# A change to a kernel

A Trainium2 kernel in raw Bass. Each change is traced through the code before it is run; then its result is given, and at the end why.

## The inputs

From the reference program:

~~~python
D_MODEL = 1024
BATCH = 1
SEQ = 256
DEPTH = 2
MEM_LEN = 256
HEAD_DIM = 64
EPS = 1e-6
A_WIDTH = D_MODEL // 2
A_HEADS = A_WIDTH // HEAD_DIM
MOBA_BLOCK = 256
MOBA_TOPK = 3
MOBA_QCHUNK = 64
B_HEADS = 4
B_VW = D_MODEL // 4
B_DV = B_VW // B_HEADS
B_DK = B_DV // 2
B_KW = B_HEADS * B_DK
GATE_RANK = 16
GATE_TEMP = 16.0
GLA_CHUNK = 64
M_WIDTH = D_MODEL // 4
M_HEADS = 4
M_DH = M_WIDTH // M_HEADS
IN_SPLITS = (A_WIDTH, A_WIDTH, A_WIDTH, A_WIDTH,
             B_KW, B_KW, B_VW, B_VW, GATE_RANK,
             M_WIDTH, M_WIDTH)
IN_PROJ = sum(IN_SPLITS)
DEPTH_2 = 1
HG_HEADS = 8
HG_KDIM = 128
HG_VDIM = 128
HG_CHUNK = 64
HG_WIDTH_K = HG_HEADS * HG_KDIM
HG_WIDTH_V = HG_HEADS * HG_VDIM
MLA_HEADS = 8
MLA_Q_RANK = 384
MLA_KV_RANK = 256
MLA_NOPE = 128
MLA_ROPE = 64
MLA_VDIM = 128
MLA_QK_DIM = MLA_NOPE + MLA_ROPE
ROPE_THETA = 10000.0
Q_BLOCK = 128
N_BRANCH = 2
IN_COLS = sum(IN_SPLITS_2)
N_GROUPS = 8
EXPERTS_PER_GROUP = 8
TOP_K_IN_GROUP = 2
EXPERT_FF = 512
def setup_inputs(seed=0):
    out = dict(first_inputs(seed))
    for name, value in second_inputs(seed + 1).items():
        if name != "x":
            out[name + "_2"] = value
    return out
def setup_inputs(seed=0):
    import zlib
    import numpy as np
    out = dict(_drawn_inputs(seed))
    spreads = {}
    factors = {'g_pre': 4.266,
     'g_q_moba': 3.509,
     'g_k_moba': 7.122,
     'g_gla_out': 5.162,
     'g_mem': 8.0,
     'g_q_mem': 8.0,
     'g_k_mem': 7.326,
     'attn_norm_w_2': 3.013,
     'hg_out_norm_w_2': 21.8,
     'mla_q_norm_w_2': 8.0,
     'mla_kv_norm_w_2': 8.0,
     'router_group_b_2': 32.232,
     'router_expert_b_2': 46.352,
     'final_norm_w_2': 8.084,
     'hg_lower_bound_2': 4.0,
     'ffn_norm_w_2': 8.0,
     'router_group_w_2': 4.666,
     'router_expert_w_2': 4.92,
     'expert_w1_2': 4.604,
     'expert_w3_2': 4.298,
     'expert_w2_2': 4.328}
    for name, (base, spread) in spreads.items():
        noise = np.random.default_rng([zlib.crc32(name.encode()), seed]).standard_normal(out[name].shape)
        drawn = base * np.exp(spread * noise) if base else spread * noise
        out[name] = __import__('jax').numpy.asarray(drawn.astype(out[name].dtype))
    for name, factor in factors.items():
        out[name] = (out[name] * factor).astype(out[name].dtype)
    return out
~~~

## The kernel

This version passes the check below. Parts that the changes do not touch are left out, as marked.

~~~python
from collections import deque
from contextlib import ExitStack, nullcontext
import concourse.bass as bass
from concourse import mybir
F32 = mybir.dt.float32
I32 = mybir.dt.int32
F32R = mybir.dt.float32r
ALU = mybir.AluOpType
ACTF = mybir.ActivationFunctionType
AXX = mybir.AxisListType.X
D = 1024
NE = 64
# ... lines 13 to 25 left out
for _n, _w in [("ident", 128), ("U", 512), ("UX", 256), ("MB", 128), ("Dm", 384), ("CM", 384), ("Lt", 128),
# ... lines 27 to 68 left out
    def at(self, *name):
        return (None, 0) if self.dry else self.value[name]
# ... lines 71 to 77 left out
    def wait_ge(self, sem, value):
        if sem is not None and self.met.get(sem.name, 0) < value:
            self.met[sem.name] = value
            self.e.wait_ge(sem, value)
# ... lines 82 to 93 left out
class Plan:
    def __init__(self):
        self.steps, self.pool, self.filled, self.turns = [], deque(range(8)), [0] * 8, {}
# ... lines 97 to 99 left out
    def get(self):
        b = self.pool.popleft()
        self.filled[b] += 1
        return b, self.filled[b]
    def put(self, *banks):
        self.pool.extend(b for b, _ in banks)
# ... lines 106 to 143 left out
def order_of_work(uses):
# ... lines 145 to 223 left out
        B = get()
# ... lines 225 to 227 left out
    def step(*what, banks=(), buffers=()):
        def one():
            add(*what)
            put(*banks)
# ... lines 232 to 248 left out
        through = set()
# ... lines 250 to 353 left out
    def layer(l):
# ... lines 355 to 423 left out
        def outs():
# ... lines 425 to 430 left out
            for h, k in [(h, k) for ks in BY_TURN for h in range(2) for k in ks]:
# ... lines 432 to 435 left out
                if k == 3:
                    add("residual", l, h, bs[h])
# ... lines 438 to 457 left out
        B = get()
# ... lines 459 to 617 left out
        live, before = [], None
# ... lines 619 to 675 left out
    def ends():
# ... lines 677 to 689 left out
        add("residual", 2, 0, bs)
# ... lines 691 to 705 left out
        add("residual", 2, 1, bs)
        A, B = get(), get()
# ... lines 708 to 717 left out
def program(nc, A, out, cap=CAP):
    with ExitStack() as ctx:
        def sem(n):
            return ctx.enter_context(nc.semaphore(n))
# ... lines 722 to 731 left out
        banks = [ctx.enter_context(nc.psum_tensor(f"ps{i}", [128, 512], F32)) for i in range(8)]
        def ps(B):
            return banks[B[0]]
# ... lines 735 to 743 left out
        xk = oG
# ... lines 745 to 846 left out
        ident = c("ident")
# ... lines 848 to 855 left out
        pe_moe, pe_x = sem("pe_moe"), sem("pe_x")
# ... lines 857 to 861 left out
        dve_route, dve_moe = sem("dve_route"), sem("dve_moe")
        fp_x, fv_x, fp_up, fp_turn, fp_down, fa_silu, fa_norm, fv_hid, fv_turned, fv_sum, fv_norm, fv_out, f_out = (
            sem(n) for n in ("fp_x", "fv_x", "fp_up", "fp_turn", "fp_down", "fa_silu", "fa_norm", "fv_hid", "fv_turned", "fv_sum", "fv_norm",
                             "fv_out", "f_out"))
        uses = streams(A)
        plan = order_of_work(uses)
        book = Book()
        mark, at, ever = book.mark, book.at, book.ever
        NU = len(uses)
        def slot_of(u):
            s = 6 if u == NU - 1 else u % 2
            return slots[s][:, 0:uses[u][2] * uses[u][3]].rearrange("p (k n) -> p k n", k=uses[u][2])
        def columns(u, k, half):
            plane = slot_of(u)[:, k, :]
            if uses[u][0] == "fold":
                return in_runs(plane, 8)[:, :, 4 * half:4 * half + 4]
            return plane if half is None else plane[:, 512 * half:512 * half + 512]
        def landed(u, k=0):
            if u == 0:
                return s_first[k // 4], 16
            if u == NU - 1:
                return s_w[6], 16
            return s_w[u % 2], 16 * ((u + 1) // 2)
        RING = [7, 8, 1 - NU % 2, 4, NU % 2, 6, 2, 3, 5]
        NR = len(RING)
        EARLY = [len(range(2, NU - 1, 2)), len(range(1, NU - 1, 2)), 0, 0, 0, 0, 1, 0, 0]
        def expert_slot(m):
            k = 8 if m % 3 < 2 else 4
            return slots[RING[m % NR]].rearrange("p (k n) -> p k n", k=k)
        def expert_landed(m):
            s = RING[m % NR]
            return s_w[s], 16 * (EARLY[s] + m // NR + 1)
        def operand(lhs, k):
            if lhs[0] == "o":
                hi, lo = os_[k // 4]
                return hi[:, k % 4, :], lo[:, k % 4, :], ("T", lhs, k // 2 * 2)
            hi, lo = {"h": hr, "om": hr, "m": mTr, "oa": oar, "y": oar}[lhs[0]]
            return hi[:, k, :], lo[:, k, :], ("T", {"h": lhs[-1], "m": "mem"}.get(lhs[0], lhs[0]), k // 2 * 2)
        def turned(n, k2):
            pair = slice(k2, k2 + 2)
            if n in (0, 1, 2):
                return x, p(("gpre0", "gpre1", "gattn")[n])[:, pair], hr[0][:, pair, :], hr[1][:, pair, :]
            if n == "mem":
                return memx, None, mTr[0][:, pair, :], mTr[1][:, pair, :]
            if n == "oa":
                return oG, p("ghg")[:, pair], oar[0][:, pair, :], oar[1][:, pair, :]
            if n == "om":
                return om, None, hr[0][:, pair, :], hr[1][:, pair, :]
            if n == "y":
                return y, None, oar[0][:, pair, :], oar[1][:, pair, :]
            hi, lo = os_[k2 // 4]
            g = p(f"ggla{n[1]}")[:, 4:6] if k2 == 4 else None
            return oG, g, hi[:, k2 % 4:k2 % 4 + 2, :], lo[:, k2 % 4:k2 % 4 + 2, :]
        def in_runs(ap, n):
            return ap.rearrange("p (c k) -> p c k", k=n)
        def by_place(ap, n):
            return ap.rearrange("p (c k) -> p k c", k=n)
        ring = mem(184, 3072)
        SEGS = {"mem": [(0, 0, 256), (1, 256, 256)], "moba": [(0, 0, 128), (1, 128, 256)], "mla": [(0, 0, 128), (1, 128, 256)]}
        HEADS = {"mem": 4, "moba": 8, "mla": 8}
        BEFORE = {("moba", 0): ("mem", 0), ("mem", 1): ("moba", 0), ("moba", 1): ("mem", 1)}
        def place(a, i, what):
            wid = 512 if a[0] == "mem" else 384
            nS, nP = (0, 3) if a[0] == "mem" else (2, 4)
            j = {"S": i % 2, "P": nS + i % nP, "T": nS + nP + i % 2}[what]
            return ring[:, j * wid:j * wid + wid], nP
        def stats(i):
            return asm[:, i % 8 * 4:i % 8 * 4 + 2], asm[:, i % 8 * 4 + 2:i % 8 * 4 + 4]
        HEADWISE = {"qm": (4, 256), "mk": (4, 256), "q": (8, 512), "k": (8, 512)}
        def linear(l):
            return attb, EXb, KXb, QXb
# ... lines 933 to 939 stand in the diff
                b, n = B
                w.wait_ge(*ever("outA", b, n - 1))
                w.wait_ge(*ever("outV", b, n - 1))
            def turns(B, src, n, names):
                for j in range(n):
                    i = e.transpose(ps(B)[:, j * 128:j * 128 + 128], src[:, j * 128:j * 128 + 128], ident)
                i.then_inc(mark(pe_turn, ("in", *B), *names), 1)
            for kind, *s in plan.steps:
                if kind == "mult":
                    q, lhs, k, jobs, first, final = s
                    hi, lo, ready = operand(lhs, k)
                    wh, wl = RW[q % NRW]
                    w.wait_ge(*at("lo", q))
                    w.wait_ge(*at(*ready))
                    for j, (t, c0, n, B, o) in enumerate(jobs):
                        if first and o == 0:
                            room(B)
                        last = j == len(jobs) - 1 or jobs[j + 1][3] != B
                        for m, (hp, wp) in enumerate(((hi, wh), (hi, wl), (lo, wh))):
                            st, en = first and m == 0 and o == 0, final and m == 2
                            if t is None:
                                i = e.matmul(ps(B)[:, o:o + 256], wp[:, 0, c0:c0 + 128], hp, start=st, stop=en,
                                             skip_group_check=True)
                            else:
                                i = e.matmul(ps(B)[:, o:o + n], hp[:, t * 128:t * 128 + 128], wp[:, 0, c0:c0 + n], start=st,
                                             stop=en, skip_group_check=True)
                        names = ([("in", *B)] if final and last else []) + ([("used", q)] if j == len(jobs) - 1 else [])
                        if names:
                            i.then_inc(mark(pe_mult, *names), 1)
                elif kind == "turn":
                    n, k2, B = s
                    src = turned(n, k2)[0]
                    w.wait_ge(s_id, 16)
                    if n == 0:
                        w.wait_ge(s_x[k2 // 4], 16)
                    elif n == "mem":
                        w.wait_ge(s_mem, 16)
                    elif n in (1, 2):
                        w.wait_ge(*at("new x", n - 1, k2 // 4, 0))
                        w.wait_ge(*at("new x", n - 1, k2 // 4, 1))
                    elif n == "oa":
                        w.wait_ge(*at("oh", 1))
                    elif n == "om":
                        w.wait_ge(*at("fin", ("mla",), 7))
                    elif n == "y":
                        w.wait_ge(*at("y", k2 // 4))
                    elif k2 == 4:
                        w.wait_ge(*at("ob", n[1], 1))
                    elif k2 == 6:
                        w.wait_ge(*at("fin", ("mem", n[1]), 3))
                    else:
                        w.wait_ge(*at("gated", n[1], k2))
                    room(B)
                    for k in range(2):
                        for t in range(2):
                            i = e.transpose(ps(B)[:, k * 256 + t * 128:k * 256 + t * 128 + 128],
                                            src[:, t, (k2 + k) * 128:(k2 + k) * 128 + 128], ident)
                    i.then_inc(mark(pe_turn, ("in", *B)), 1)
                elif kind == "decay":
                    l, B, _ = s
                    w.wait_ge(*at("rb", l))
                    w.wait_ge(s_gu[l], 16)
                    room(B)
                    for t in range(2):
                        i = e.matmul(ps(B)[:, t * 128:t * 128 + 128], rbT[0:16, t * 128:t * 128 + 128],
                                     wgu[0:16, l * 128:l * 128 + 128], start=True, stop=True)
                    i.then_inc(mark(pe_full, ("in", *B)), 1)
                elif kind == "turn k":
                    l, what, t, nt, B = s
                    w.wait_ge(*at("normed", what, l, t))
                    room(B)
                    turns(B, ntb[nt[1]], HEADWISE[what][1] // 128, [("F", *nt)])
                elif kind == "scores":
                    a, i, B = s
                    r = slice(64 * (i % 2), 64 * (i % 2) + 64)
                    if a[0] == "mem":
# ... lines 1016 to 1018 left out
                        room(B)
# ... lines 1020 to 1022 left out
                    elif a[0] == "moba":
# ... lines 1024 to 1026 left out
                        room(B)
                        e.matmul(ps(B)[:, 0:128], qT[r, i // 2, 0:128], kT1[r, i // 2, 0:128], start=True, stop=True)
                        m = e.matmul(ps(B)[:, 128:384], qT[r, i // 2, 128:256], kT1[r, i // 2, 0:256], start=True, stop=True)
                    else:
# ... lines 1031 to 1036 left out
                        room(B)
# ... lines 1038 to 1042 left out
                elif kind == "turn p":
# ... lines 1044 to 1046 left out
                    room(B)
                    turns(B, P, P.shape[1] // 128, [("pt", a, i)])
                elif kind == "values":
# ... lines 1050 to 1055 left out
                    room(B)
# ... lines 1057 to 1062 left out
                elif kind == "gla decay":
# ... lines 1064 to 1066 left out
                    room(B)
                    e.matmul(ps(B)[:, :], lfb[:, t, :], c("U"), start=True, stop=True).then_inc(mark(pe_lin, ("in", *B)), 1)
                    room(DX)
                    e.matmul(ps(DX)[:, 0:128], lfb[:, t, :], c("UX")[:, t * 128:t * 128 + 128], start=True,
                             stop=True).then_inc(mark(pe_lin, ("in", *DX)), 1)
                elif kind in ("gla near", "gla far"):
# ... lines 1073 to 1076 left out
                    if kind == "gla near":
                        w.wait_ge(*at("qe", *Q[0]))
                        room(P0)
                        e.matmul(ps(P0)[:, :], KE[:, 384:512], QE_[Q[0][1]], start=True, stop=True).then_inc(
                            mark(pe_lin, ("F", *Q[0])), 1)
                        room(P1)
# ... lines 1083 to 1092 left out
                elif kind == "gla cross":
# ... lines 1094 to 1096 left out
                    room(CX)
                    e.matmul(ps(CX)[:, :], KXb, QXb, start=True, stop=True).then_inc(mark(pe_lin, ("in", *CX)), 1)
                elif kind == "gla out":
# ... lines 1100 to 1104 left out
                    room(O)
# ... lines 1106 to 1111 left out
                elif kind == "spread":
                    B, = s
                    w.wait_ge(*at("diag"))
                    room(B)
# ... lines 1116 to 1118 left out
                elif kind == "turn f":
                    half, t, nt, B = s
                    w.wait_ge(*at("nf", half, t))
                    room(B)
                    turns(B, ntb[nt[1]], 4, [("F", *nt)])
                elif kind == "turn cq":
                    t, nt, B = s
                    w.wait_ge(*at("ncq", t))
                    room(B)
                    turns(B, ntb[nt[1]], 3, [("F", *nt)])
                elif kind == "turn ckv":
                    t, nt, B = s
                    w.wait_ge(*at("nckv", t))
                    room(B)
                    turns(B, ntb[nt[1]], 3, [("F", *nt)])
                elif kind == "turn qp":
                    half, t, nt, B = s
                    w.wait_ge(*at("nqp", half, t))
                    room(B)
                    turns(B, ntb[nt[1]], 2, [("F", *nt)])
                elif kind == "qn":
# ... lines 1140 to 1144 left out
                    room(B)
# ... lines 1146 to 1151 left out
                elif kind == "qp":
                    u, half, t, nt, B = s
                    W = slot_of(u)
                    room(B)
# ... lines 1156 to 1159 left out
                elif kind == "kn":
# ... lines 1161 to 1165 left out
                    room(B)
# ... lines 1167 to 1172 left out
                elif kind == "mla v":
                    u, t, half, B = s
                    W = slot_of(u)
                    room(B)
# ... lines 1177 to 1181 left out
                elif kind == "hg decay":
# ... lines 1183 to 1185 left out
                    room(B)
                    e.matmul(ps(B)[:, :], lf[:, t, h * 128:h * 128 + 128], c("U"), start=True, stop=True).then_inc(
                        mark(pe_lin, ("in", *B)), 1)
                    if h4 == 0:
                        room(DX)
                    e.matmul(ps(DX)[:, h4 * 128:h4 * 128 + 128], lf[:, t, h * 128:h * 128 + 128],
                             c("UX")[:, t * 128:t * 128 + 128], start=True, stop=True).then_inc(
                        mark(pe_lin, *([("in", *DX)] if h4 == 3 else [])), 1)
                elif kind == "hg products":
                    g, t, h4, P0, P1, K, Q = s
                    KE, QE = KE_[K[1]], QE_[Q[1]]
                    w.wait_ge(*at("qe", *Q))
                    w.wait_ge(*at("ke", *K))
                    if h4 == 0:
                        room(P0)
                        room(P1)
                    e.matmul(ps(P0)[:, h4 * 128:h4 * 128 + 128], KE[:, 384:512], QE[:, 0:128], start=True, stop=True)
                    for lev, j0, i0, n in regions():
                        i = e.matmul(ps(P1)[j0:j0 + n, h4 * 128 + i0:h4 * 128 + i0 + n],
                                     KE[:, (lev - 1) * 128 + j0:(lev - 1) * 128 + j0 + n],
                                     QE[:, lev * 128 + i0:lev * 128 + i0 + n], start=True, stop=True, skip_group_check=True)
                    more = [("in", *P0), ("in", *P1)] if h4 == 3 else []
                    i.then_inc(mark(pe_lin, ("F", *K), ("F", *Q), *more), 1)
                elif kind == "hg cross":
                    g, CX = s
                    w.wait_ge(*at("kx2", g))
                    w.wait_ge(*at("qx2", g))
                    room(CX)
                    for h4 in range(4):
                        hs = slice(h4 * 128, h4 * 128 + 128)
                        i = e.matmul(ps(CX)[:, hs], scr[4][:, hs], scr[5][:, hs], start=True, stop=True)
                    i.then_inc(mark(pe_lin, ("in", *CX)), 1)
                elif kind == "hg out":
                    g, t, O = s
                    w.wait_ge(*at("att2", g, t))
                    w.wait_ge(*at("v", g, 0))
                    w.wait_ge(*at("v", g, 1))
                    if t == 1:
                        w.wait_ge(*at("ax2", g))
                    room(O)
                    for h4 in range(4):
                        hs = slice(h4 * 128, h4 * 128 + 128)
                        vs = slice((4 * g + h4) * 128, (4 * g + h4) * 128 + 128)
                        if t == 1:
                            e.matmul(ps(O)[:, hs], scr[2][:, hs], v[:, 0, vs], start=True, stop=False)
                        i = e.matmul(ps(O)[:, hs], scr[t][:, hs], v[:, t, vs], start=t == 0, stop=True)
                    i.then_inc(mark(pe_lin, ("in", *O), *([("pv2", g)] if t else [])), 1)
                elif kind == "turn x":
                    k0, A_, B = s
                    w.wait_ge(*at("used", plan.final["om",]))
                    room(A_)
                    room(B)
                    for t in range(2):
                        w.wait_ge(*at("new x", 2, k0 // 4, t))
                        for k in range(4):
                            i = e.transpose(ps((A_, B)[k // 2])[:, k % 2 * 256 + t * 128:k % 2 * 256 + t * 128 + 128],
                                            xk[:, t, (k0 + k) * 128:(k0 + k) * 128 + 128], ident)
                            if t and k % 2:
                                i.then_inc(mark(pe_turn, ("in", *(A_, B)[k // 2])), 1)
                elif kind == "logits":
                    k0, B = s
                    if k0 == 0:
                        w.wait_ge(s_wr, 32)
                        room(B)
                    for k in range(k0, k0 + 4):
                        w.wait_ge(*at("T", 3, k // 2 * 2))
                        for t in range(2):
                            i = e.matmul(ps(B)[:, t * 128:t * 128 + 72], hT[:, k, t * 128:t * 128 + 128], Wr[:, k, :],
                                         start=k == 0 and t == 0, stop=k == 7, skip_group_check=True)
# ... lines 1255 to 1267 stand in the diff
                for t in range(2):
                    w.wait_ge(*at("oh", "g", g, t))
                    i = e.matmul(B, reach[:, t, :], OH[:, t].bitcast(F32).rearrange("p e s -> p (e s)"), start=t == 0, stop=t == 1)
                i.then_inc(mark(pe_x, ("in r", g)), 1)
            def gather(g, n, k):
                B = first_banks[n % 4][:, 0:256] if g == 0 else B7[:, 256:512]
                if g == 0:
                    for half in range(2):
# ... lines 1276 to 1281 stand in the diff
                    w.wait_ge(*(at("x", g, k - 1) if k else at("r", g)))
                    w.wait_ge(*ever("ct", 8 * (g - 1) + k - 1))
                for t in range(2):
                    w.wait_ge(*at("oh", "g", g, t))
                    hot, ks = OH[:, t].rearrange("p e s -> p (e s)"), slice(k * 128, k * 128 + 128)
                    if g:
                        i = e.matmul(B, xk[:, t, ks], hot.bitcast(F32), start=t == 0, stop=t == 1)
                    else:
                        part = slice(k % 4 * 128, k % 4 * 128 + 128)
                        e.matmul(B, ghi[k // 4][:, t, part], hot, start=t == 0, stop=False)
                        i = e.matmul(B, glo[k // 4][:, t, part], hot, start=False, stop=t == 1)
                i.then_inc(mark(pe_x, ("in x", g, k)), 1)
            def up(ex, which):
                q = ex % 8 * 32
                B = (B4, B5)[which]
                m = 3 * ex + which
                Wn, Xs = expert_slot(m), XS[ex // 8 % 2]
                w.wait_ge(*expert_landed(m))
                if ex:
                    w.wait_ge(*at("ys", ex - 1, which))
                for i in range(2):
                    for j in range(4):
                        k = 2 * j + i
                        w.wait_ge(*at("x", ex // 8, k))
                        o = e.matmul(B[32 * j:32 * j + 32, :], Xs[:, k, q:q + 32], Wn[:, k, :], start=i == 0, stop=i == 1)
                o.then_inc(mark(pe_moe, ("up", ex, which), ("expert", m)), 1)
            def combine(ex, h):
                w.wait_ge(*at("ct", ex))
# ... lines 1310 to 1320 stand in the diff
                for t in range(2):
                    for h in range(2):
                        w.wait_ge(*at("ys", ex, h))
                        e.matmul(acc[t][h][:, :], CT[ex % 2][:, t * 128:t * 128 + 128], Ys[:, h * 512:h * 512 + 512],
                                 start=False, stop=True).then_inc(mark(pe_moe, ("sum", t, h)), 1)
            def down(ex, h):
                B, m = (B4, B5)[h], 3 * ex + 2
                W2 = expert_slot(m)
                w.wait_ge(*at("hid", ex))
                w.wait_ge(*expert_landed(m))
                w.wait_ge(*at("h", ex, h))
                for j in range(4):
                    i = e.matmul(B[32 * j:32 * j + 32, :], hid[ex % 2][:, 32 * j:32 * j + 32], W2[:, j, h * 512:h * 512 + 512],
                                 start=True, stop=True)
                i.then_inc(mark(pe_moe, ("y", ex, h), *([("expert", m)] if h else [])), 1)
            def turn_h(ex, h):
                w.wait_ge(*at("h", ex, h))
                if h:
                    w.wait_ge(*at("sil", ex))
                elif ex:
                    w.wait_ge(*at("hid", ex - 1))
                for j in range(4):
                    i = e.matmul(B6[:, 128 * h + 32 * j:128 * h + 32 * j + 32], (H1s, H3s)[h][:, j * 128:j * 128 + 128], c("S4"),
                                 start=True, stop=True)
                i.then_inc(mark(pe_moe, ("h turned", ex, h)), 1)
            def turn_c(ex):
                g = ex // 8
                w.wait_ge(*at("oc", g))
                if ex:
                    w.wait_ge(*at("ct", ex - 1))
                if g < 7:
                    w.wait_ge(*at("x", g + 1, ex % 8))
                for t in range(2):
                    for j in range(4):
                        i = e.matmul(B7[32 * j:32 * j + 32, t * 128:t * 128 + 128], OC[:, t, ex % 8], ident, start=True, stop=True)
                i.then_inc(mark(pe_moe, ("in ct", ex)), 1)
            scales(0)
            for n, k in enumerate(FIRST):
                gather(0, n, k)
            for ex in range(NE - 1):
                g = ex // 8
                up(ex, 0)
                if ex:
                    combine(ex - 1, 0)
                up(ex, 1)
                if ex == 1:
                    w.wait_ge(*at("mxr"))
                    w.wait_ge(*at("hid", 0))
                    e.transpose(B6[0:1, 0:128], mxr, ident).then_inc(mark(pe_moe, ("worst",)), 1)
                    w.wait_ge(*at("worst out"))
                turn_h(ex, 0)
                if ex:
                    combine(ex - 1, 1)
                turn_h(ex, 1)
                if ex == 0:
                    down(ex, 0)
                    down(ex, 1)
                if g < 7:
                    if ex % 8 == 0:
                        scales(g + 1)
                    gather(g + 1, 0, ex % 8)
                else:
                    turn_c(ex)
                if ex:
                    down(ex, 0)
# ... lines 1386 to 1393 stand in the diff
            turn_h(ex, 0)
            combine(ex - 1, 1)
            turn_c(ex)
            up(ex, 1)
            turn_h(ex, 1)
            down(ex, 0)
            down(ex, 1)
            combine_last()
            w.wait_ge(*at("flag"))
            over = e.value_load(flagi[0:1, 0:1])
            with e.If(over > 0):
                w.wait_ge(fv_x, 4)
                for i, B in enumerate((*acc[1], B4, B5)):
                    for k in range(2):
                        for t in range(2):
                            o = e.transpose(B[:, k * 256 + t * 128:k * 256 + t * 128 + 128],
                                            xk[:, t, (2 * i + k) * 128:(2 * i + k) * 128 + 128], ident)
                    o.then_inc(fp_x, 1)
                w.wait_ge(fv_x, 8)
                for n in range(2 * NE):
                    ex, t = divmod(n, 2)
                    for i, B in ((0, B4), (1, B5)):
                        w.wait_ge(f_w[0], 16 * (ex + 1))
                        w.wait_ge(f_w[1], 16 * (ex + 1))
                        w.wait_ge(f_w[2], 16 * (ex + 1))
                        if n:
                            w.wait_ge(fv_hid, n)
                        W = slots[i].rearrange("p (k n) -> p k n", k=8)
                        for k in range(8):
                            o = e.matmul(B[:, :], hT[:, k, t * 128:t * 128 + 128], W[:, k, :], start=k == 0, stop=k == 7)
                    o.then_inc(fp_up, 1)
                    w.wait_ge(fv_hid, n + 1)
                    if n:
                        w.wait_ge(fv_turned, n)
                    for j in range(4):
                        o = e.transpose(B6[:, j * 128:j * 128 + 128], H3s.rearrange("p (f j) -> p j f", j=4)[:, j, :], ident)
                    o.then_inc(fp_turn, 1)
                    w.wait_ge(fv_turned, n + 1)
                    if n:
                        w.wait_ge(fv_sum, 2 * n)
                    W = slots[2].rearrange("p (k n) -> p k n", k=4)
                    for h in range(2):
                        for j in range(4):
                            o = e.matmul(acc[0][h][:, :], Ys[:, j * 128:j * 128 + 128], W[:, j, h * 512:h * 512 + 512],
                                         start=j == 0, stop=j == 3)
                    o.then_inc(fp_down, 1)
            e.end_ifs()
        def scalar(e):
            w = Waits(e)
            table = [None]
            def use(want):
                if want != table[0]:
                    table[0] = want
                    e.preload_act_table_set(want)
            def run(o, i, f, scale=1.0, **more):
                if f in TABLES:
                    use(TABLES[f])
                return e.activation(o, i, f, scale=scale, **more)
            def copy(o, i, scale=1.0):
                return e.activation(o, i, ACTF.Copy, scale=scale)
            def phase(n):
                for q in ("pe", "act", "dve"):
                    w.wait_ge(*at("end", n, q))
            def root(what, width, *key):
                ms, r0 = (o[:, 0:width] for o in guess[what])
                use(EXP_LN)
                w.wait_ge(*at("ms", *key))
# ... lines 1461 to 1472 left out
            for kind, *s in plan.steps:
# ... lines 1474 to 1482 left out
                elif kind == "turn":
# ... lines 1484 to 1489 left out
                    elif n == "om":
                        w.wait_ge(*at("used", plan.final["h", 2]))
                    elif n == "y":
                        w.wait_ge(*at("used", plan.final["oa",]))
# ... lines 1494 to 1500 left out
                elif kind == "split":
                    q, = s
                    u, kp, n, half = plan.pieces[q]
# ... lines 1504 to 1584 left out
                elif kind == "exp":
# ... lines 1586 to 1597 left out
                    B = plan.scores[a, i]
# ... lines 1599 to 1675 left out
                elif kind == "residual":
                    l, half, bs = s
                    cs = slice(half * 512, half * 512 + 512)
                    for t in range(2):
                        w.wait_ge(*at("new x", l, half, t))
                        run(ntb[t] if l == 2 else oG[:, t, cs], (xk if l == 2 else x)[:, t, cs], ACTF.Square,
                            accum_out=squares[:, 2 * half + t:2 * half + t + 1]).then_inc(
                            mark(act_norm, ("squares", l, half, t)), 1)
                elif kind == "parts":
                    half, t = s
                    cs = slice(half * 512, half * 512 + 512)
                    w.wait_ge(*at("new x", 2, half, t))
                    copy(ghi[half][:, t, :], xk[:, t, cs]).then_inc(mark(act_moe, ("ghi", half, t)), 1)
# ... lines 1689 to 1799 left out
            for ex in range(NE):
                w.wait_ge(*at("up", ex, 0))
                w.wait_ge(*ever("h turned", ex - 1, 0))
                copy(H1s.rearrange("p (j f) -> p j f", j=4), B4[:, :].rearrange("p (f j) -> p j f", j=4)).then_inc(
# ... lines 1804 to 1806 left out
                run(sil[ex % 2], B6[:, 0:128], ACTF.Silu).then_inc(mark(act_moe, ("sil", ex)), 1)
                if ex == NE - 1:
                    use(EXP_LN)
                for h in range(1 + (ex == NE - 1)):
                    w.wait_ge(*at("y", ex, h))
                    w.wait_ge(*ever("combined", ex - 1, h))
                    copy(Ys[:, 512 * h:512 * h + 512], (B4, B5)[h][:, :]).then_inc(mark(act_moe, ("ys", ex, h)), 1)
            def end_squares(t, h):
                w.wait_ge(*at("sum", t, h))
                run(dump[t + 2 * h], acc[t][h][:, :], ACTF.Square,
# ... lines 1817 to 1835 left out
            with e.If(over > 0):
                w.wait_ge(*at("out", 1, 1))
                e.preload_act_table_set(SILU)
                for n in range(2 * NE):
# ... lines 1840 to 1843 left out
                    e.activation(H1s, B4[:, :], ACTF.Silu, scale=SS[3][:, n % 2:n % 2 + 1]).then_inc(fa_silu, 1)
# ... lines 1845 to 1854 left out
        def vector(e):
# ... lines 1856 to 1921 left out
            def low(half, t):
                cs = slice(half * 512, half * 512 + 512)
                w.wait_ge(*at("order", t))
                w.wait_ge(*at("new x", 2, half, t))
# ... lines 1926 to 1928 left out
                tt(glo[half][:, t, :], xk[:, t, cs], ghi[half][:, t, :].bitcast(F32), ALU.subtract).then_inc(
                    mark(dve_route, ("glo", half, t)), 1)
            for kind, *s in plan.steps:
# ... lines 1932 to 1974 left out
                elif kind == "split":
                    q, = s
                    u, kp, n, part = plan.pieces[q]
# ... lines 1978 to 2200 left out
                elif kind == "residual":
                    l, half, bs = s
                    for t in range(2):
                        o, i = x[:, t, half * 512:half * 512 + 512], ps(bs[t])[:, :]
                        w.wait_ge(*at("in", *bs[t]))
                        if l == 2:
                            w.wait_ge(*at("order", t))
                            o, i = xk[:, t, half * 512:half * 512 + 512].rearrange("p (k c) -> p k c", k=4), by_place(i, 4)
                        else:
                            w.wait_ge(*(at("new x", l - 1, half, t) if l else (s_x[half], 16)))
                        tt(o, o, i, ALU.add).then_inc(mark(dve_out, ("new x", l, half, t), ("outV", *bs[t])), 1)
                elif kind == "order":
                    t, = s
                    for half in range(2):
                        w.wait_ge(*at("new x", 1, half, t))
                    for k in (0, 2, 4, 6):
                        w.wait_ge(*at("T", "oa", k))
                    copy(xk[:, t, :].rearrange("p (k c) -> p k c", k=8), by_place(x[:, t, :], 8)).then_inc(
# ... lines 2219 to 2251 left out
                elif kind == "spread":
                    w.wait_ge(*at("rstd", "row", 2))
                    for t in range(2):
                        o = ts(diag[:, t, :], ident, SS[2][:, t:t + 1], None, ALU.mult)
# ... lines 2256 to 2303 left out
                    half, sq = s
                    cs = slice(half * 512, half * 512 + 512)
                    for t in range(2):
                        w.wait_ge(*at("hg silu", half, t))
                        w.wait_ge(*at("og", half, t))
                        names = [("oh", half)] if t else []
                        tt(oG[:, t, cs], sqb[sq[t][1]], oG[:, t, cs], ALU.mult).then_inc(mark(dve_out, ("F", *sq[t]), *names), 1)
                elif kind == "branch a":
                    half, bs = s
                    phase("mixers")
                    for t in range(2):
                        w.wait_ge(*at("in", *bs[t]))
                        w.wait_ge(*at("sa", t, half))
                        cs = slice(half * 512, half * 512 + 512)
                        tt(y[:, t, cs], ps(bs[t])[:, :], sa[:, t, cs], ALU.mult).then_inc(
                            mark(dve_out, ("ya", t, half), ("outV", *bs[t])), 1)
                elif kind == "branch b":
                    half, bs = s
                    cs = slice(half * 512, half * 512 + 512)
                    for t in range(2):
                        w.wait_ge(*at("in", *bs[t]))
                        w.wait_ge(*at("sb", t, half))
                        tt(sb_[:, t, cs], sb_[:, t, cs], ps(bs[t])[:, :], ALU.mult).then_inc(mark(dve_out, ("outV", *bs[t])), 1)
                        w.wait_ge(*book.newest)
                        tt(y[:, t, cs], y[:, t, cs], sb_[:, t, cs], ALU.add).then_inc(
                            mark(dve_out, *([("y", half)] if t else [])), 1)
                elif kind == "end":
                    book.also("end", s[0], "dve")
            rsqrt("late", SS[3], "row", 3)
            low(1, 0)
            phase(2)
            for t in range(2):
                o = stt(Lg[:, t, :], ps(plan.logits)[:, t * 128:t * 128 + 72], SS[3][:, t:t + 1], p("rbias"), ALU.mult, ALU.add)
            o.then_inc(mark(dve_route), 1)
            def preceding(v8, o):
                d4 = pairs.rearrange("p (t e f) -> p t e f", t=2, e=8)
                w.wait_ge(*book.newest)
                tt(d4, bc(v8, 2, 8), bc(v8, 3, 8), ALU.subtract).then_inc(mark(dve_route), 1)
                w.wait_ge(*book.newest)
                tt(d4, d4, bc(c("tie").rearrange("p (e f) -> p e f", e=8), 1, 2), ALU.is_ge).then_inc(mark(dve_route), 1)
                w.wait_ge(*book.newest)
                total(o, d4, ALU.add).then_inc(mark(dve_route), 1)
                w.wait_ge(*book.newest)
            gl = Lg[:, :, 0:8]
            preceding(gl, before_g)
            ts(ohg, before_g, 0.5, None, ALU.is_lt).then_inc(mark(dve_route), 1)
            w.wait_ge(*book.newest)
            t4 = tmp.rearrange("p (t g e) -> p t g e", t=2, g=8)
            tt(t4, Lg[:, :, 8:72].rearrange("p t (g e) -> p t g e", g=8), bc(ohg, 3, 8), ALU.mult).then_inc(mark(dve_route), 1)
            w.wait_ge(*book.newest)
            total(es, tmp.rearrange("p (t g e) -> p t e g", t=2, g=8), ALU.add).then_inc(mark(dve_route), 1)
            preceding(es, before_e)
            for t in range(2):
                o = stt(Sel[:, t, :].rearrange("p (g e) -> p g e", g=8), bc(before_e[:, t, :], 1, 8), 1.5, bc(ohg[:, t, :], 2, 8),
                        ALU.is_lt, ALU.mult)
            o.then_inc(mark(dve_route, ("sel",)), 1)
            for t in range(2):
                o = ts(reach[:, t, :], c("ones"), SS[3][:, t:t + 1], None, ALU.mult)
            o.then_inc(mark(dve_route, ("reach",)), 1)
            low(1, 1)
            w.wait_ge(*at("ranks"))
            stt(rk, banks[6][:, 0:128].rearrange("p (t e) -> p t e", t=2), 1.0, Sel, ALU.add, ALU.mult).then_inc(
                mark(dve_route, ("ranks out",)), 1)
            w.wait_ge(*book.newest)
            def onehots(g):
                w.wait_ge(*ever("in x", g - 1, 7))
                w.wait_ge(*ever("oc", g - 1))
                for t in range(2):
# ... lines 2372 to 2378 stand in the diff
                for t in range(2):
                    w.wait_ge(*at("oh", "g", g, t))
                w.wait_ge(*at("cw"))
                w.wait_ge(*ever("in ct", 8 * g - 1))
                for t in range(2):
                    o = tt(OC[:, t], OH[:, t].bitcast(F32), bc(Cw[:, t, 8 * g:8 * g + 8], 2, CAP), ALU.mult)
                o.then_inc(mark(dve_moe, ("oc", g)), 1)
            def gathered(g, n, k):
                B = first_banks[n % 4][:, 0:256] if g == 0 else B7[:, 256:512]
                w.wait_ge(*at("r", g))
                w.wait_ge(*at("in x", g, k))
                if g >= 2:
                    w.wait_ge(*at("up", 8 * g - 9, 1))
                stt(XS[g % 2][:, k, :], B, p("gffn")[:, k:k + 1], R, ALU.mult, ALU.mult).then_inc(mark(dve_moe, ("x", g, k)), 1)
            onehots(0)
            scales(0)
            for n, k in enumerate(FIRST):
                gathered(0, n, k)
            ts(s8, before_e, 1.5, None, ALU.is_lt).then_inc(mark(dve_route), 1)
            total(gmx, gl, ALU.max).then_inc(mark(dve_route), 1)
            total(emx, es, ALU.max).then_inc(mark(dve_route), 1)
            w.wait_ge(*book.newest)
            tt(gx, gl, bc(gmx, 2, 8), ALU.subtract).then_inc(mark(dve_route, ("gx",)), 1)
            tt(es, es, bc(emx, 2, 8), ALU.subtract).then_inc(mark(dve_route, ("es",)), 1)
            w.wait_ge(*at("gx exp"))
            total(gs, gx, ALU.add).then_inc(mark(dve_route), 1)
            w.wait_ge(*book.newest)
            e.reciprocal(gs, gs).then_inc(mark(dve_route), 1)
            w.wait_ge(*at("es exp"))
            total(den, es, ALU.add).then_inc(mark(dve_route), 1)
            w.wait_ge(*book.newest)
            e.reciprocal(den, den).then_inc(mark(dve_route), 1)
            w.wait_ge(*book.newest)
            tt(es, es, bc(den, 2, 8), ALU.mult).then_inc(mark(dve_route), 1)
            w.wait_ge(*book.newest)
            tt(c8, es, s8, ALU.mult).then_inc(mark(dve_route), 1)
            w.wait_ge(*book.newest)
            total(den, c8, ALU.add).then_inc(mark(dve_route), 1)
            w.wait_ge(*book.newest)
            e.reciprocal(den, den).then_inc(mark(dve_route), 1)
            w.wait_ge(*book.newest)
            tt(den, den, gs, ALU.mult).then_inc(mark(dve_route), 1)
            w.wait_ge(*book.newest)
            tt(c8, c8, bc(den, 2, 8), ALU.mult).then_inc(mark(dve_route), 1)
            w.wait_ge(*book.newest)
            tt(Cw.rearrange("p t (g e) -> p t g e", g=8), bc(ohg, 3, 8), bc(c8, 2, 8), ALU.mult).then_inc(
                mark(dve_route, ("cw",)), 1)
            ts(cov, rk, float(cap), None, ALU.is_gt).then_inc(mark(dve_route), 1)
            w.wait_ge(*book.newest)
            tt(cov, cov, Cw, ALU.mult).then_inc(mark(dve_route), 1)
            w.wait_ge(*book.newest)
            for t in range(2):
                o = ts(cov[:, t, :], cov[:, t, :], SS[3][:, t:t + 1], None, ALU.mult)
            o.then_inc(mark(dve_route), 1)
            def turned_c(m):
                w.wait_ge(*at("in ct", m))
                w.wait_ge(*ever("combined", m - 2, 1))
                copy(CT[m % 2], B7[:, 0:256]).then_inc(mark(dve_moe, ("ct", m)), 1)
            for m in range(NE):
                g = m // 8
                if m == NE - 1:
                    turned_c(m)
                w.wait_ge(*at("up", m, 1))
                w.wait_ge(*ever("h turned", m - 1, 1))
                copy(H3s.rearrange("p (j f) -> p j f", j=4), B5[:, :].rearrange("p (f j) -> p j f", j=4)).then_inc(
                    mark(dve_moe, ("h", m, 1)), 1)
                if m == 1:
                    total(mxr, rk.rearrange("p t e -> p (t e)"), ALU.max).then_inc(mark(dve_moe, ("mxr",)), 1)
                    w.wait_ge(*at("worst"))
                    total(fl[0:1, 0:1], B6[0:1, 0:128], ALU.max).then_inc(mark(dve_moe, ("worst out",)), 1)
# ... lines 2449 to 2455 left out
                tt(hid[m % 2], sil[m % 2], B6[:, 128:256], ALU.mult).then_inc(mark(dve_moe, ("hid", m)), 1)
                if m == 0:
                    weighted(0)
                if g < 7:
# ... lines 2460 to 2465 left out
                    copy(Ys[:, 512:1024], B5[:, :]).then_inc(mark(dve_moe, ("ys", m, 1)), 1)
# ... lines 2467 to 2470 left out
                if g == 7 and m < NE - 1:
                    w.wait_ge(*at("y", m, 1))
                    w.wait_ge(*ever("combined", m - 1, 1))
                    copy(Ys[:, 512:1024], B5[:, :]).then_inc(mark(dve_moe, ("ys", m, 1)), 1)
            def weigh(t):
                w.wait_ge(*at("end squares", t, 0))
                tt(weighed[:, t, :], acc[t][0][:, :], fw[:, 0:512], ALU.mult).then_inc(mark(dve_norm, ("weighed", t)), 1)
# ... lines 2478 to 2494 left out
            def end_out(t):
                stt(done_[:, t, 512:1024], acc[t][1][:, :], SS["end"][:, t:t + 1], fw[:, 512:1024], ALU.mult, ALU.mult).then_inc(
# ... lines 2497 to 2508 left out
            with e.If(over > 0):
                for t in range(2):
                    for h in range(2):
                        copy(x[:, t, h * 512:h * 512 + 512], acc[t][h][:, :]).then_inc(fv_x, 1)
                for i, B in enumerate((*acc[1], B4, B5)):
# ... lines 2514 to 2516 left out
                for n in range(2 * NE):
                    m, t = divmod(n, 2)
# ... lines 2519 to 2522 left out
                    stt(H3s, B5[:, :], cov[:, t, m:m + 1], H1s, ALU.mult, ALU.mult).then_inc(fv_hid, 1)
# ... lines 2524 to 2526 left out
                    copy(Ys[:, 0:512], B6[:, :]).then_inc(fv_turned, 1)
# ... lines 2528 to 2530 left out
                    for h in range(2):
                        o = x[:, t, h * 512:h * 512 + 512]
                        tt(o, o, acc[0][h][:, :], ALU.add).then_inc(fv_sum, 1)
# ... lines 2534 to 2550 left out
        def sync(e):
# ... lines 2552 to 2555 left out
            def weights(u):
# ... lines 2557 to 2562 left out
                elif u >= 2:
                    w.wait_ge(*at(*plan.ends[u - 2]))
                e.dma_start(slot_of(u), uses[u][1]).then_inc(landed(u)[0], 16)
            def expert(m):
                ex, which = divmod(m, 3)
                src = A[("expert_w1_2", "expert_w3_2", "expert_w2_2")[which]][0, ex]
# ... lines 2569 to 2572 left out
                elif m < 6:
                    w.wait_ge(*at(*plan.ends[(NU - 3, None, NU - 2, NU - 1)[m - 2]]))
                elif m < NR:
                    w.wait_ge(*at("used", len(plan.pieces) - 1))
                else:
                    w.wait_ge(*at("expert", m - NR))
                k = 8 if which < 2 else 4
# ... lines 2580 to 2625 left out
        for engine in (tensor, scalar, vector, sync):
# ... lines 2627 to 2633 left out
def constants():
# ... lines 2635 to 2639 left out
    put("ident", np.eye(128))
# ... lines 2641 to 2711 left out
~~~

## The check

Each version is built for the chip and then run in the instruction-level simulator with its race detector on. The run must end, and the outputs must be finite and agree with the reference within bounds. A version can fail by a data race, a semaphore race, a deadlock, NaN or inf, wrong values, a read of memory that it has not written, or a refusal by the build. The simulator fills memory that was never written with NaN and refuses most reads of bytes that still belong to an earlier tile.

## Change 1, to the kernel above

~~~diff
--- before.py
+++ after.py
@@ -933,7 +933,7 @@
         acc = [[banks[0], banks[1]], [banks[2], banks[3]]]
         B4, B5, B6, B7 = banks[4:8]
         FIRST = (0, 2, 4, 6, 1, 3, 5, 7)
-        first_banks = banks[0], banks[1], banks[2], B7
+        first_banks = B4, B5, B6, B7
         def tensor(e):
             w = Waits(e)
             def room(B):
@@ -1255,13 +1255,22 @@
                     i.then_inc(mark(pe_full, ("logits", k0)), 1)
                 elif kind == "end":
                     book.also("end", s[0], "pe")
+            for t in range(2):
+                for h in range(2):
+                    w.wait_ge(*at("new x", 2, h, t))
+            for b in (0, 1, 2, 3, 4, 7):
+                room((b, plan.filled[b] + 1))
+            for t in range(2):
+                for h in range(2):
+                    e.matmul(acc[t][h][:, :], ident, xk[:, t, :].rearrange("p (k c) -> p c k", k=8)[:, 64 * h:64 * h + 64, :],
+                             start=True, stop=False)
             w.wait_ge(*at("sel"))
             ranks = banks[6][:, 0:128]
             e.matmul(ranks, c("Lt"), Sel.rearrange("p t e -> p (t e)"), start=True, stop=False, skip_group_check=True)
             e.matmul(ranks[:, 64:128], c("ones"), Sel[:, 0, :], start=False, stop=True, skip_group_check=True).then_inc(
                 mark(pe_full, ("ranks",)), 1)
             def scales(g):
-                B = banks[3][:, 0:256] if g == 0 else B7[:, 256:512]
+                B = B7[:, 0:256] if g == 0 else B7[:, 256:512]
                 w.wait_ge(*at("reach"))
                 if g:
                     w.wait_ge(*at("x", g - 1, 7))
@@ -1276,6 +1285,8 @@
                         for t in range(2):
                             w.wait_ge(*at("glo", half, t))
                     w.wait_ge(*at("ranks out"))
+                    if n == 3:
+                        w.wait_ge(*at("r", 0))
                     if n >= 4:
                         w.wait_ge(*at("x", 0, FIRST[n - 4]))
                 else:
@@ -1310,11 +1321,8 @@
                 w.wait_ge(*at("ys", ex, h))
                 for t in range(2):
                     i = e.matmul(acc[t][h][:, :], CT[ex % 2][:, t * 128:t * 128 + 128], Ys[:, h * 512:h * 512 + 512],
-                                 start=ex == 0, stop=False)
+                                 start=False, stop=False)
                 i.then_inc(mark(pe_moe, ("combined", ex, h)), 1)
-            def residual(t, h):
-                e.matmul(acc[t][h][:, :], ident, xk[:, t, :].rearrange("p (k c) -> p c k", k=8)[:, 64 * h:64 * h + 64, :],
-                         start=False, stop=False)
             def combine_last():
                 ex = NE - 1
                 w.wait_ge(*at("ct", ex))
@@ -1386,8 +1394,6 @@
                     down(ex, 1)
                 if g < 7:
                     turn_c(ex)
-                if 9 <= ex < 13:
-                    residual(*divmod(ex - 9, 2))
             ex = NE - 1
             up(ex, 0)
             combine(ex - 1, 0)
@@ -2372,7 +2378,7 @@
                     tt(OH[:, t], bc(rk[:, t, 8 * g:8 * g + 8], 2, CAP), bc(c("places"), 1, 8), ALU.is_equal).then_inc(
                         mark(dve_moe, ("oh", "g", g, t)), 1)
             def scales(g):
-                B = banks[3][:, 0:256] if g == 0 else B7[:, 256:512]
+                B = B7[:, 0:256] if g == 0 else B7[:, 256:512]
                 w.wait_ge(*at("in r", g))
                 copy(R, B).then_inc(mark(dve_moe, ("r", g)), 1)
             def weighted(g):
~~~

### Trace

1. Hunks in order.
   - `first_banks` goes from banks 0, 1, 2, 7 to B4, B5, B6, B7.
   - After the plan loop, PE waits for all four `new x` of layer 2. It calls `room` for banks 0, 1, 2, 3, 4, 7, then writes the residual into `acc[t][h]` (banks 0 to 3) with `start=True`.
   - PE `scales(0)` moves from bank 3 to `B7[:, 0:256]`.
   - `gather` at g = 0, n = 3 gains a wait on `("r", 0)`.
   - `combine` loses `start=ex == 0`, and the function `residual` is removed.
   - The calls at ex 9 to 12 go.
   - DVE `scales(0)` reads `B7[:, 0:256]`.

2. Accumulation bits. Does `start=False` on the first `combine` still add to the right thing? Each residual matmul writes [128, 512] fp32, one full bank with all four quadrants, with `start=True`. The Trainium skill's PSUM page says such a matmul clears the written bits over the bank and quadrants, overwrites, and sets them. Every later matmul there before the `If(over > 0)` branch, `combine(0..62)` and `combine_last`, uses `start=False` and adds. The gathers and `scales(0)` have left banks 0 to 3, so nothing else restarts those banks before the tail. The sum is the same set of terms in another order.

3. Operands of the residual. `ident` and `xk` are the same expressions that the removed function used: 64 by 8 gives 512 columns. `xk` is last written by "residual" with l = 2, which marks `("new x", 2, half, t)`; all four (h, t) are awaited. The operands are written before they are read.

4. Old contents of banks 0 to 3. `room((b, plan.filled[b] + 1))` waits on `outA` and `outV` of fill number `filled[b]`, the last one. One reader is not marked that way: the router's `stt(Lg[:, t, :], ps(plan.logits)...)` increments only `dve_route`, without `outV`. Is `plan.logits` one of banks 0 to 3? The `get()` calls that decide it are only partly printed, so the bank is not shown. The list leaves out 5 and 6, but that proves nothing. This stays open and carries no weight.

5. B7 shared by `scales(0)` and gather n = 3. PE `scales(0)` writes `B7[:, 0:256]` and marks `("in r", 0)`. DVE waits on it, runs `copy(R, B)` and marks `("r", 0)`. Gather n = 3 (k = 6) now waits on `at("r", 0)` before its first matmul. Gather n = 7 (k = 7) waits on `at("x", 0, FIRST[3])`, that is `x(0, 6)`, the DVE read of n = 3. The bank passes hand to hand with a wait each time.

6. B6 between the ranks and gather n = 2. `ranks` is written in `banks[6][:, 0:128]` and read by the DVE `stt(rk, ...)`, which marks `("ranks out",)`. Every gather at g = 0 waits on `at("ranks out")`. n = 6 waits on `x(0, 4)`. Inside the gather phase B6 is ordered.

7. Gathers at g = 0 by bank, with FIRST = (0, 2, 4, 6, 1, 3, 5, 7):
   - B4: n = 0 holds k = 0, n = 4 holds k = 1.
   - B5: n = 1 holds k = 2, n = 5 holds k = 3.
   - B6: n = 2 holds k = 4, n = 6 holds k = 5.
   - B7: n = 3 holds k = 6, n = 7 holds k = 7.

   The DVE runs `gathered(0, n, k)` in the same order, so its `x` marks on `dve_moe` come as k = 0, 2, 4, 6, 1, 3, 5, 7, each one count above the last. The second-round reads therefore come after `x(0, 6)`.

8. Who writes these banks next? After the gathers PE enters `up(0, 0)` with `B = (B4, B5)[which]`, so B is B4. It waits on `expert_landed(0)`, a weight DMA. `if ex:` is false for ex = 0, so no `ys` wait applies. Then comes the loop `for i in range(2): for j in range(4): k = 2 * j + i`:
   - i = 0, j = 0: waits on `x(0, 0)`, writes `B4[0:32, :]` with `start=True`.
   - i = 0, j = 1, 2, 3: waits on `x(0, 2)`, `x(0, 4)`, `x(0, 6)`, writes `B4[32:64]`, `B4[64:96]`, `B4[96:128]`.
   - i = 1: only here does it wait on `x(0, 1)`, `x(0, 3)`, `x(0, 5)`, `x(0, 7)`.

   Does anything make PE wait for the DVE read of k = 1 out of B4 before i = 0 writes there?

9. Test against the last gathers. The highest count PE has awaited when it leaves the gather loop is that of `x(0, 6)`, from n = 7. The read of k = 1 is `stt(XS[0][:, 1, :], B4[:, 0:256], ...)`, and its mark is `x(0, 1)`, one count higher. The waits at i = 0 ask for `x(0, 0)`, `x(0, 2)`, `x(0, 4)`, `x(0, 6)`, all already met. The `expert_landed(0)` semaphore is raised by a weight DMA; the printed `expert` waits name plan ends, uses or earlier experts, though the lines for the smallest m are left out. Its data does not depend on the gather reads.

   So nothing printed orders the four i = 0 matmuls of `up(0, 0)` after the DVE read of k = 1 in B4. The write covers all 128 partitions and all 512 columns of that bank; the read covers columns 0 to 255 of the same partitions. PE queue order puts `up` after gather n = 4, which only protects the writer, not the reader on another engine. The PSUM page calls a TensorE write and a VectorE access to one bank and quadrant at the same time a collision, and asks for semaphores by bank.

10. Was this gap harmless before? Earlier `first_banks` were 0, 1, 2 and B7, so B4 had no gather reader when `up(0, 0)` started. The move opens it.

11. The other banks at the same point. `up(0, 1)` writes B5, but `up(0, 0)` at i = 1 has by then waited on all of x(0, 1), x(0, 3), x(0, 5), x(0, 7), so the B5 reads are over. `turn_h(0, 0)` writes B6 after that too. `scales(1)` and `gather(1, 0, 0)` use B7 later still. Only B4 is exposed.

12. Deadlock check. The moved residual waits only on DVE and ACT work of the plan (`new x`, `outA`, `outV`). DVE does not need PE's ranks until after it has routed, and `r(0)` needs only `reach`, the one-hots and the PE `scales(0)` issued before gather 0. No cycle appears in the printed lines.

13. Weighing. The accumulation change holds, and the B7 and B6 handovers are closed by `("r", 0)` and `("ranks out",)`. The fault is in B4: the first four matmuls of `up(0, 0)` overwrite the bank that still holds the k = 1 gather, with no wait on `x(0, 1)`. The missing order exists on every schedule, so the race detector should report it before any value is compared; wrong values in `XS[0][:, 1, :]` would be the later symptom. The unseen logits bank could only add a second race of the same kind. The forecast is a data race on PSUM bank 4.

Verdict before the run: it fails with a data race (chance of passing: 5 in 100).

### Result

The version failed with a data race.

~~~text
PsumBankConflict: PSUM bank conflict (core 0): PE WRITE(ps4) and the earlier DVE READ(ps4) both use PSUM bank 4, partitions 0-31, and nothing orders them: the earlier instruction is DVE instruction #977 and engine PE is only synchronized with DVE instructions through #976.
Prior Instruction I-16133 : DVE TensorScalarPtr wait:S[pe_x]>=6 out=[dt.float32@arena_set+28928:[[52736, 128], [1, 256]]] in=[dt.float32@ps4_set:[[512, 128], [1, 256]], dt.float32@arena_set+37710:[[52736, 128], [1, 1]], dt.float32@arena_set+51456:[[52736, 128], [1, 256]]] op0=AluOpType.mult reverse0=False op1=AluOpType.mult reverse1=False apply_transpose=False is_tensor_scalar_addr=False is_scalar_tensor_tensor=True is_tensor_tensor_scan=False negate_second_output=False  update:S[dve_moe]++1
Current Instruction I-3910 :  PE Matmult wait:S[s_w7]>=16 out=[dt.float32@ps4_set:[[512, 32], [1, 512]]] in=[dt.float32@arena_set+38400:[[52736, 128], [1, 512]], dt.float32@arena_set+28672:[[52736, 128], [1, 32]]] start_tensor_calc=True stop_tensor_calc=False tile_size=(128, 32) tile_position=(0, 0) 
~~~

## Trying a fix

Steps 8 and 9 found this. DVE #977, waiting for pe_x>=6 and writing 28672+256, is the k = 1 read of ps4; PE had synchronized only through #976, x(0, 6). The repair adds x(0, 1) before `up(0, 0)`; x(0, 3) likewise states the B5 handover.

~~~diff
--- before.py
+++ after.py
@@ -1311,4 +1311,6 @@
                 if ex:
                     w.wait_ge(*at("ys", ex - 1, which))
+                else:
+                    w.wait_ge(*at("x", 0, FIRST[4 + which]))
                 for i in range(2):
                     for j in range(4):
~~~

The `x` mark of k = 1 fires when its read of B4 completes, so no matmul of `up(0, 0)` can write the bank earlier. Gather n = 4 is already issued, and that DVE read does not need `up`, so no cycle arises. The residual matmuls ran before the reported conflict without a message, which speaks against a race on the logits bank. What remains is a fault in later, partly unprinted work; a pass is likely. Chance of passing: 90 in 100.

The patched version passed the check.

The pass confirms that waiting for x(0, 1) before the first write to B4 cures the race; the patched version was not run on a chip. The wait for x(0, 3) adds no order, since the i = 1 waits of `up(0, 0)` already cover it. Every moved bank and the early residual stay. What is given up is the start of `up(0, 0)` beside the read of k = 1, an overlap that B4 cannot allow.

## Why change 1 failed

The deciding rule, from the PSUM page and enforced by the check, is that accesses by two engines to one bank and quadrant need a semaphore between them. Queue order on PE does not hold a write back for a DVE read.

In the passing kernel the same loop was safe because `first_banks` was banks 0, 1, 2 and B7: bank 4 held no gather. An overlap on a chip would collide, and the read would mostly get wrong data (not run).

The trace in hindsight. Steps 8 and 9 decided it, and they hold.

Step 4 left the logits bank open and rightly gave it no weight. The patched version keeps those lines and passes, so no such race is detected there; the logits bank itself remains unprinted. Step 11's claim that B4 alone was exposed agrees with the code: the patch's wait for B5 asks for a read that PE has already awaited.

To carry over. When PSUM scratch is moved onto a bank that a later matmul loop writes, check that the loop's first write to each quadrant is ordered, directly or through other waits, after the last access that another engine makes there for the old contents; waits spread through the loop's later trips come too late.
